# Sharing the rounding of the normalised activations between ScalarE and VectorE, reordering the first weight group's rounding, and an early square root before the final norm

A Trainium2 kernel in raw Bass, reviewed for correctness before it was run.

## The reference

~~~python
import math, functools
import jax, jax.numpy as jnp
from jax import lax
import numpy as np
D_MODEL = 1024
BATCH = 1
SEQ = 256
DEPTH = 1
CHUNK = 64
DN_HEADS = 8
DN_HEAD_DIM = 64
DN_WIDTH = DN_HEADS * DN_HEAD_DIM
CONV_WIDTH = 4
POOL_GROUPS = 4
POOL_WINDOWS = (2, 4, 8, 16)
POOL_WIDTH = D_MODEL // 2
POOL_GROUP_DIM = POOL_WIDTH // POOL_GROUPS
N_BRANCH = 2
IN_WIDTH = 3 * DN_WIDTH + DN_WIDTH + 2 * DN_HEADS + POOL_WIDTH + N_BRANCH * D_MODEL
N_EXPERTS = 32
TOP_K = 4
D_FF = D_MODEL
SWIGLU_LIMIT = 7.0
SWIGLU_ALPHA = 1.702
NORM_EPS = 1e-6
kernel_name = "hybrid_deltanet_pool_moe_block"
def rms_norm(x, g):
    xf = x.astype(jnp.float32)
    y = xf * lax.rsqrt(jnp.mean(xf * xf, axis=-1, keepdims=True) + NORM_EPS)
    return (y * g.astype(jnp.float32)).astype(x.dtype)
def l2_normalize(t):
    return t * lax.rsqrt(jnp.sum(t * t, axis=-1, keepdims=True) + NORM_EPS)
def causal_depthwise_conv(u, w):
    K = w.shape[0]
    L = u.shape[1]
    up = jnp.pad(u, ((0, 0), (K - 1, 0), (0, 0)))
    return sum(up[:, j:j + L] * w[j] for j in range(K))
def chunked_gated_delta_rule(q, k, v, beta, g):
    B, H, L, dk = q.shape
    dv = v.shape[-1]
    n = L // CHUNK
    rs = lambda t: t.reshape(B, H, n, CHUNK, *t.shape[3:])
    q, k, v, beta, g = rs(q), rs(k), rs(v), rs(beta), rs(g)
    G = jnp.cumsum(g, axis=-1)
    causal = jnp.tril(jnp.ones((CHUNK, CHUNK), dtype=bool))
    strict = jnp.tril(jnp.ones((CHUNK, CHUNK), dtype=bool), -1)
    decay = jnp.exp(jnp.where(causal, G[..., :, None] - G[..., None, :], -jnp.inf))
    kk = jnp.einsum('bhncd,bhned->bhnce', k, k)
    A = jnp.where(strict, beta[..., :, None] * kk * decay, 0.0)
    eye = jnp.eye(CHUNK, dtype=jnp.float32)
    T = lax.linalg.triangular_solve(eye + A, jnp.broadcast_to(eye, A.shape),
                                    left_side=True, lower=True)
    eG = jnp.exp(G)
    W = jnp.einsum('bhnce,bhned->bhncd', T, k * (beta * eG)[..., None])
    U = jnp.einsum('bhnce,bhned->bhncd', T, v * beta[..., None])
    qk = jnp.einsum('bhncd,bhned->bhnce', q, k) * decay
    qg = q * eG[..., None]
    kd = k * jnp.exp(G[..., -1:] - G)[..., None]
    glast = jnp.exp(G[..., -1])
    def step(S, inp):
        Wc, Uc, qkc, qgc, kdc, gc = inp
        v_new = Uc - jnp.einsum('bhcd,bhdv->bhcv', Wc, S)
        o = jnp.einsum('bhcd,bhdv->bhcv', qgc, S) + jnp.einsum('bhce,bhev->bhcv', qkc, v_new)
        S = S * gc[..., None, None] + jnp.einsum('bhcd,bhcv->bhdv', kdc, v_new)
        return S, o
    xs = tuple(jnp.moveaxis(t, 2, 0) for t in (W, U, qk, qg, kd, glast))
    S0 = jnp.zeros((B, H, dk, dv), jnp.float32)
    _, o = lax.scan(step, S0, xs)
    return jnp.moveaxis(o, 0, 2).reshape(B, H, L, dv)
def trailing_mean(u, w):
    L = u.shape[1]
    cs = jnp.cumsum(u.astype(jnp.float32), axis=1)
    cs = jnp.pad(cs, ((0, 0), (w, 0), (0, 0)))
    window_sum = cs[:, w:] - cs[:, :L]
    count = jnp.minimum(jnp.arange(L) + 1, w).astype(jnp.float32)
    return (window_sum / count[None, :, None]).astype(u.dtype)
def multiscale_pool(u, pool_w, pool_scale):
    B, L, _ = u.shape
    ug = u.reshape(B, L, POOL_GROUPS, POOL_GROUP_DIM)
    pooled = jnp.stack([trailing_mean(ug[:, :, i], POOL_WINDOWS[i]) for i in range(POOL_GROUPS)],
                       axis=2) - ug
    y = jnp.einsum('blgc,gcd->blgd', pooled, pool_w)
    return y.reshape(B, L, POOL_WIDTH) * pool_scale
def moe_ffn(h, w_router, b_router, w_gate_up, b_gate_up, w_down, b_down):
    B, L, D = h.shape
    t = h.reshape(B * L, D)
    logits = (t @ w_router + b_router).astype(jnp.float32)
    top_v, top_i = lax.top_k(logits, TOP_K)
    top_w = jax.nn.softmax(top_v, axis=-1)
    comb = jnp.sum(jax.nn.one_hot(top_i, N_EXPERTS, dtype=jnp.float32) * top_w[..., None],
                   axis=1).astype(h.dtype)
    y = jnp.zeros_like(t)
    for e in range(N_EXPERTS):
        gu = t @ w_gate_up[e] + b_gate_up[e]
        gate, up = gu[:, :D_FF], gu[:, D_FF:]
        gate = jnp.minimum(gate, SWIGLU_LIMIT)
        up = jnp.clip(up, -SWIGLU_LIMIT, SWIGLU_LIMIT)
        act = gate * jax.nn.sigmoid(SWIGLU_ALPHA * gate) * (up + 1.0)
        y = y + comb[:, e:e + 1] * (act @ w_down[e] + b_down[e])
    return y.reshape(B, L, D)
def setup_inputs(seed: int = 0) -> dict:
    key = jax.random.key(seed)
    ks = jax.random.split(key, 24)
    f32 = jnp.float32
    nrm = lambda k, shape, s: jax.random.normal(k, shape, f32) * s
    dt = jnp.exp(jax.random.uniform(ks[4], (DEPTH, DN_HEADS), f32,
                                    math.log(1e-3), math.log(1e-1)))
    return {
        "x": jax.random.normal(ks[0], (BATCH, SEQ, D_MODEL), f32),
        "g_mix": 1.0 + nrm(ks[1], (DEPTH, D_MODEL), 0.02),
        "w_in": nrm(ks[2], (DEPTH, D_MODEL, IN_WIDTH), D_MODEL ** -0.5),
        "conv_w": nrm(ks[3], (DEPTH, CONV_WIDTH, 3 * DN_WIDTH), CONV_WIDTH ** -0.5),
        "a_log": jnp.log(jax.random.uniform(ks[5], (DEPTH, DN_HEADS), f32, 1.0, 16.0)),
        "dt_bias": dt + jnp.log(-jnp.expm1(-dt)),
        "dn_norm": 1.0 + nrm(ks[6], (DEPTH, DN_HEAD_DIM), 0.02),
        "w_up_a": nrm(ks[7], (DEPTH, DN_WIDTH, D_MODEL), DN_WIDTH ** -0.5),
        "pool_w": nrm(ks[8], (DEPTH, POOL_GROUPS, POOL_GROUP_DIM, POOL_GROUP_DIM), POOL_GROUP_DIM ** -0.5),
        "pool_scale": 1.0 + nrm(ks[9], (DEPTH, POOL_WIDTH), 0.02),
        "w_up_b": nrm(ks[10], (DEPTH, POOL_WIDTH, D_MODEL), POOL_WIDTH ** -0.5),
        "w_out": nrm(ks[11], (DEPTH, D_MODEL, D_MODEL), D_MODEL ** -0.5),
        "g_ffn": 1.0 + nrm(ks[12], (DEPTH, D_MODEL), 0.02),
        "w_router": nrm(ks[13], (DEPTH, D_MODEL, N_EXPERTS), D_MODEL ** -0.5),
        "b_router": nrm(ks[14], (DEPTH, N_EXPERTS), 0.01),
        "w_gate_up": nrm(ks[15], (DEPTH, N_EXPERTS, D_MODEL, 2 * D_FF), D_MODEL ** -0.5),
        "b_gate_up": nrm(ks[16], (DEPTH, N_EXPERTS, 2 * D_FF), 0.01),
        "w_down": nrm(ks[17], (DEPTH, N_EXPERTS, D_FF, D_MODEL), D_FF ** -0.5),
        "b_down": nrm(ks[18], (DEPTH, N_EXPERTS, D_MODEL), 0.01),
        "g_final": 1.0 + nrm(ks[19], (D_MODEL,), 0.02),
    }
def reference(x, g_mix, w_in, conv_w, a_log, dt_bias, dn_norm, w_up_a, pool_w, pool_scale,
              w_up_b, w_out, g_ffn, w_router, b_router, w_gate_up, b_gate_up, w_down, b_down,
              g_final):
    f32 = jnp.float32
    B, L, D = x.shape
    sizes = [3 * DN_WIDTH, DN_WIDTH, DN_HEADS, DN_HEADS, POOL_WIDTH]
    split_idx = [int(s) for s in np.cumsum(sizes)]
    for l in range(DEPTH):
        h = rms_norm(x, g_mix[l])
        p = h @ w_in[l]
        qkv, z, b_raw, a_raw, u, gates = jnp.split(p, split_idx, axis=-1)
        qkv = jax.nn.silu(causal_depthwise_conv(qkv, conv_w[l]))
        q, k, v = jnp.split(qkv, 3, axis=-1)
        heads = lambda t: t.reshape(B, L, DN_HEADS, DN_HEAD_DIM).transpose(0, 2, 1, 3).astype(f32)
        q = l2_normalize(heads(q)) * (DN_HEAD_DIM ** -0.5)
        k = l2_normalize(heads(k))
        v = heads(v)
        beta = jax.nn.sigmoid(b_raw.astype(f32)).transpose(0, 2, 1)
        g = (-jnp.exp(a_log[l].astype(f32))
             * jax.nn.softplus(a_raw.astype(f32) + dt_bias[l].astype(f32))).transpose(0, 2, 1)
        o = chunked_gated_delta_rule(q, k, v, beta, g).transpose(0, 2, 1, 3)
        o = rms_norm(o, dn_norm[l]) * jax.nn.silu(z.reshape(B, L, DN_HEADS, DN_HEAD_DIM).astype(f32))
        y_a = o.reshape(B, L, DN_WIDTH).astype(x.dtype) @ w_up_a[l]
        y_b = multiscale_pool(u, pool_w[l], pool_scale[l]) @ w_up_b[l]
        gate_a, gate_b = jnp.split(jax.nn.sigmoid(gates), N_BRANCH, axis=-1)
        x = x + (gate_a * y_a + gate_b * y_b) @ w_out[l]
        x = x + moe_ffn(rms_norm(x, g_ffn[l]), w_router[l], b_router[l], w_gate_up[l],
                        b_gate_up[l], w_down[l], b_down[l])
    return rms_norm(x, g_final)
_drawn_inputs = setup_inputs
def setup_inputs(seed=0):
    import zlib
    import numpy as np
    out = dict(_drawn_inputs(seed))
    spreads = {}
    factors = {'dn_norm': 2.827,
     'b_gate_up': 8.0,
     'b_down': 24.017,
     'g_final': 23.0,
     'pool_scale': 3.717,
     'b_router': 3.071}
    for name, (base, spread) in spreads.items():
        noise = np.random.default_rng([zlib.crc32(name.encode()), seed]).standard_normal(out[name].shape)
        drawn = base * np.exp(spread * noise) if base else spread * noise
        out[name] = __import__('jax').numpy.asarray(drawn.astype(out[name].dtype))
    for name, factor in factors.items():
        out[name] = (out[name] * factor).astype(out[name].dtype)
    return out
~~~

## The kernel before

This version passed the check below.

Parts that the change does not touch are left out, as marked.

~~~python
from contextlib import ExitStack
import concourse.bass as bass
import numpy as np
from concourse import mybir
F32 = mybir.dt.float32
F32R = mybir.dt.float32r
I32 = mybir.dt.int32
ALU = mybir.AluOpType
ACT = mybir.ActivationFunctionType
AX = mybir.AxisListType
P = 128
D = 1024
L = 256
TT = L // P
KD = D // P
HEADS, HD = 8, 64
HP = HEADS // 2
C = 64
NCH = L // C
SLOTS = HP * NCH
HALF = SLOTS // 2
DN = HEADS * HD
TAPS = 4
POOLS = (2, 4, 8, 16)
UPAD = 16
E = 32
TOP_K = 4
F = D
LIMIT, ALPHA = 7.0, 1.702
EPS = 1e-6
CAP = 64
ROUNDS = L // CAP
UNIT = 2 * D
GU_UNITS = KD
WD_UNITS = F // P // 2
UNITS = GU_UNITS + WD_UNITS
RING = 16
BATCH = 4
GROUP = 4
assert GROUP * UNITS % RING == 0 and E % GROUP == 0
LEVELS = (2, 4, 8, 16, 32)
# ... lines 42 to 48 left out
NCONST = _at
# ... lines 50 to 54 left out
NPARAM = _at
MARK, GONE = -3.2e38, -3.3e38
def const_table():
    t = np.zeros((P, NCONST), np.float32)
    p = np.arange(P)[:, None]
    j = np.arange(P)[None, :]
    e = np.arange(C)[None, :]
    r, c = p // C, p % C
    def put(name, value):
# ... lines 64 to 78 left out
    for hp in range(HP):
        a, at = CONSTS["head_sum"][0] + hp * HEADS, CONSTS["head_row"][0] + hp * P
        t[:, a:a + HEADS] = np.arange(HEADS)[None, :] == 2 * hp + r
        t[:, at:at + P] = p == 2 * hp + j // C
    tok = np.arange(UPAD)
    put("inv", np.concatenate([1.0 / np.minimum(tok + 1, w) for w in POOLS])[None, :])
    return t
K0, Q0, V0, Z0, BA0, U0, GA0 = DN, 0, 2 * DN, 3 * DN, 4 * DN, 4 * DN + 16, 4 * DN + 16 + D // 2
GB0 = GA0 + D
GROUPS = ([("k", K0), ("k", K0 + 256), ("q", Q0), ("q", Q0 + 256), ("v", V0), ("v", V0 + 256),
           ("u", U0), ("u", U0 + 256)] + [("gb", GB0 + 256 * i) for i in range(4)]
          + [("z", Z0), ("z", Z0 + 256)] + [("ga", GA0 + 256 * i) for i in range(4)])
W_SLOTS = 4
POOL_GROUPS = 8
WUSE = ([("in", g) for g in range(len(GROUPS))] + [("pool", 0), ("pool", 1)]
        + [("ub", i) for i in range(4)] + [("ua", i) for i in range(4)]
        + [("wo", i) for i in range(4)])
W_ON_DVE = ("ub", "ua", "wo")
# ... lines 97 to 100 left out
JOBS = ([(n, h) for n in ("KT", "VT", "KK", "KQ", "AT") for h in (0, 1)]
# ... lines 102 to 108 left out
JOB = {j: n for n, j in enumerate(JOBS)}
def schedule():
    blocks = iter([("in", g, b) for g in range(6, len(GROUPS)) for b in range(2)]
                  + [("pool", i, 1) for i in range(2)] + [("ub", i, 1) for i in range(4)])
    order = []
    def jobs(*names):
        order.extend(("job",) + n for n in names)
    def filler(count=1):
        order.extend(b for b in [next(blocks, None) for _ in range(count)] if b)
    filler()
    order.append(("qsum",))
# ... lines 120 to 151 left out
ORDER = schedule()
# ... lines 153 to 156 left out
def build_program(nc, x, consts, params, w_in, pool_w, w_up_a, w_up_b, w_out, w_router,
                  w_gate_up, b_gate_up, w_down, b_down, g_final, out):
    with ExitStack() as ctx:
        below = GU_UNITS * UNIT
        with nc.sbuf_tensor("below_rounded", [P, below], F32):
            with nc.sbuf_tensor("rounded", [P, WD_UNITS * UNIT + (2 + 4 + 8 + 2) * D], F32R) as rounded:
                pass
        place, used = {}, [-below]
        def sb(name, shape, dt=F32):
            place[name] = used[0]
            used[0] += -(-int(np.prod(shape[1:])) // 8) * 8
            return ctx.enter_context(nc.sbuf_tensor(name, shape, dt))
        def rounded_at(name, first, size):
            return rounded[:, place[name] + first:place[name] + first + size]
        def sem(name):
            return ctx.enter_context(nc.semaphore(name))
        ps = ctx.enter_context(nc.psum_tensor("ps", [P, 8, 512], F32))
# ... lines 174 to 190 left out
        CP = 4 + L
# ... lines 192 to 200 left out
        LT = [slots(o), slots(0)]
        AT, N = slots(SLOTS * C), slots(2 * SLOTS * C)
# ... lines 203 to 207 left out
        w_lo = [k_rows(rounded_at(name, first, 2 * D)) for name, first in (
            ("wring", 0), ("wring", 2 * D), ("ring", (GU_UNITS + 1) * UNIT),
            ("ring", (GU_UNITS + 3) * UNIT))]
        hT_hi, hT_lo = k_rows(rounded_at("hT", 0, 2 * D)), k_rows(rounded_at("ring", GU_UNITS * UNIT, 2 * D))
        h_full = k_rows(ring[:, GU_UNITS + 2, :])
        wout_hi = k_rows(rounded_at("ring", GU_UNITS * UNIT, KD * D))
        wout_lo = k_rows(rounded_at("wout", 0, KD * D))
        mix_hi, mix_lo = hT_hi, k_rows(rounded_at("mo", 0, 2 * D))
        poolw = wout[:, 6, 0:4 * P].rearrange("p (g n) -> p g n", g=4)
        w_ba = k_rows(wout[:, 6, 4 * P:5 * P])
        WT, U = A, AT
# ... lines 219 to 241 left out
        NPOS = ROUNDS * E + 1
# ... lines 243 to 249 left out
        b_gu = wf[0:1, 0:2 * F]
        b_dn = wf[0:E, 2 * F:3 * F]
        gfin = wf[:, 3 * F:4 * F]
        def cc(name):
            a, w = CONSTS[name]
            return cst[:, a:a + w]
        def pp(name):
            a, w = PARAMS[name]
            return par[:, a:a + w]
        ident, ones, ones_blk, tri, eye = cc("ident"), cc("ones"), cc("ones_blk"), cc("tri"), cc("eye")
        head_sum, head_row = cc("head_sum"), cc("head_row")
        inv_rows = sm[0:HEADS, 256:512]
        ssx, rstd = sm[:, 0:2], sm[:, 2:4]
        half_ss = sm[:, 6:8]
        eps_c = sm[:, 5:6]
        av, ab, sp_, gtok, beta_t = (sm[:, 16 + 16 * i:32 + 16 * i].rearrange("p (t h) -> p t h", t=TT)
                                     for i in range(5))
        ea = sm[:, 96:104]
        colG, colB, colL, eG, bEG, kdf, egl = (sm[:, 112 + 16 * i:128 + 16 * i] for i in range(7))
        x_landed = [sem(f"x_landed{t}") for t in range(TT)]
        tables_landed = sem("tables_landed")
        small_landed = sem("small_landed")
        w_landed = [sem(f"w_landed{s}") for s in range(W_SLOTS)]
        upa_landed, upb_landed = sem("upa_landed"), sem("upb_landed")
        wout_landed = [sem(f"wout_landed{h}") for h in range(2)]
        late_landed = sem("late_landed")
        out_landed = sem("out_landed")
        pads_zeroed = sem("pads_zeroed")
        ss_ready, var_sqrt, rstd_ready = sem("ss_ready"), sem("var_sqrt"), sem("rstd_ready")
        h_hi_ready, h_split = sem("h_hi_ready"), sem("h_split")
        w_hi_ready, w_lo_pool, w_lo_dve = sem("w_hi_ready"), sem("w_lo_pool"), sem("w_lo_dve")
        wout_hi_ready, wout_lo_pool, wout_lo_dve = sem("wout_hi_ready"), sem("wout_lo_pool"), sem("wout_lo_dve")
        wout_used = sem("wout_used")
        mix_hi_ready, mix_lo_ready = sem("mix_hi_ready"), sem("mix_lo_ready")
        xn_ready, xT_done, hT_ready = sem("xn_ready"), sem("xT_done"), sem("hT_ready")
        w_done, w_act, w_dve = sem("w_done"), sem("w_act"), sem("w_dve")
        conv_ready, sig_ready, silu_ready = sem("conv_ready"), sem("sig_ready"), sem("silu_ready")
        sq_ready, sumsq_done, norm_sqrt, normed = (sem("sq_ready"), sem("sumsq_done"),
                                                   sem("norm_sqrt"), sem("normed"))
        ba_done, ba_read, sp_exp, decay_act = sem("ba_done"), sem("ba_read"), sem("sp_exp"), sem("decay_act")
        g_ready, cols_done, cols_ready, cols_exp, cols_all = (sem("g_ready"), sem("cols_done"),
                                                              sem("cols_ready"), sem("cols_exp"), sem("cols_all"))
        rows_done, rows_exp, rows_diff, f_exp, f_ready = (sem("rows_done"), sem("rows_exp"),
                                                          sem("rows_diff"), sem("f_exp"), sem("f_ready"))
        dn_pe, dn_dve, dn_act = sem("dn_pe"), sem("dn_dve"), sem("dn_act")
        tok_scaled, lt_ready = sem("tok_scaled"), sem("lt_ready")
        base_ready, base_t_ready = sem("base_ready"), sem("base_t_ready")
        qg_ready, s_ready = sem("qg_ready"), sem("s_ready")
        z_ready, pooled_ready, pool_step = sem("z_ready"), sem("pooled_ready"), sem("pool_step")
        inv_ready, norms_spread, o_ready = sem("inv_ready"), sem("norms_spread"), sem("o_ready")
        mix_ready, x1_ready, xn2_ready = sem("mix_ready"), sem("x1_ready"), sem("xn2_ready")
        x2T_done, h2T_ready, logits_done = sem("x2T_done"), sem("h2T_ready"), sem("logits_done")
        soft_in, soft_exp, mask_ready, count_done, route_ready = (
            sem("soft_in"), sem("soft_exp"), sem("mask_ready"), sem("count_done"), sem("route_ready"))
        combT_done, combT_ready, zero_ready = sem("combT_done"), sem("combT_ready"), sem("zero_ready")
        flag_ready = sem("flag_ready")
        dve_step = sem("dve_step")
        act_step = sem("act_step")
        unit_landed = [sem(f"unit_landed{s}") for s in range(RING)]
# ... lines 309 to 334 left out
        def low_part(eng, g, ready):
            for b in range(2):
                eng.wait_ge(w_hi_ready, 2 * g + b + 1)
                c = slice(b * P, (b + 1) * P)
                eng.tensor_tensor(w_lo[g % W_SLOTS][:, :, c], wslot[g % W_SLOTS][:, :, c],
                                  w_hi[g % 2][:, :, c].bitcast(F32), ALU.subtract).then_inc(ready, 1)
# ... lines 341 to 427 left out
        def _(pe):
# ... lines 429 to 434 left out
            def project(g, b):
# ... lines 436 to 439 left out
                for k in range(KD):
                    pe.matmul(o_, hi[:, k], hT_hi[:, k, :], start=k == 0, stop=False)
                if g < POOL_GROUPS:
                    pe.wait_ge(w_lo_pool, 2 * g + b + 1)
                else:
                    pe.wait_ge(w_lo_dve, 2 * (g - POOL_GROUPS) + b + 1)
                for k in range(KD):
                    pe.matmul(o_, lo[:, k], hT_hi[:, k, :], start=False, stop=False)
                if (g, b) == (0, 0):
                    pe.wait_ge(h_split, 4)
                for k in range(KD):
                    mm = pe.matmul(o_, hi[:, k], hT_lo[:, k, :], start=False, stop=k == KD - 1)
                if b == 1:
                    mm.then_inc(w_done, 1)
            def job(name, h):
# ... lines 455 to 459 left out
                if name in ("WS", "O", "DS"):
# ... lines 461 to 472 left out
                    for hp in range(HP):
                        for q in range(2):
                            r = slice(q * C, (q + 1) * C)
                            o_ = banks[q][:, hp * C:(hp + 1) * C]
                            if name == "WS":
# ... lines 478 to 507 left out
                        after_job(pe, (f"NT{int(level) // 2}", h))
                if name in ("WT", "U"):
                    after_job(pe, ("NT32", h))
                    pe.wait_ge(tok_scaled, 3 * (h + 1))
                for s in range(HALF):
                    sl = h * HALF + s
                    hp, n = sl // NCH, sl % NCH
                    tok = slice(n * C, (n + 1) * C)
                    for q in range(2):
                        r = slice(q * C, (q + 1) * C)
                        lt = LT[LEVELS.index(int(level)) % 2] if name[0] == "M" else None
                        a, b = {
                            "KT": lambda: (kT[r, hp, tok], eye[r]), "VT": lambda: (vT[r, hp, tok], eye[r]),
                            "KK": lambda: (kT[r, hp, tok], kT[r, hp, tok]),
                            "KQ": lambda: (kT[r, hp, tok], qT[r, hp, tok]),
                            "AT": lambda: (A[r, sl], eye[r]), "M": lambda: (lt[r, sl], T[r, sl]),
                            "TN": lambda: (TTm[r, sl], N[r, sl]), "NT": lambda: (N[r, sl], TTm[r, sl]),
                            "WT": lambda: (Kb[r, sl], TTm[r, sl]), "U": lambda: (TTm[r, sl], vtok[r, sl]),
                        }[name.rstrip("0123456789")]()
                        mm = pe.matmul(banks[q][:, s * C:(s + 1) * C], a, b, start=True, stop=True)
                mm.then_inc(dn_pe, 1)
            pe.wait_ge(tables_landed, 32)
            for t in range(TT):
                pe.wait_ge(xn_ready, t + 1)
                for k in range(KD):
                    mm = pe.transpose(ps[:, 2 + 2 * t + k // 4, (k % 4) * P:(k % 4 + 1) * P],
                                      xn[:, t, k * P:(k + 1) * P], ident)
                    if k % 4 == 3:
                        mm.then_inc(xT_done, 1)
            pe.wait_ge(h_hi_ready, 4)
            def group(g):
                project(g, 0)
                project(g, 1)
            def sums_of_squares(i):
                pe.wait_ge(sq_ready, i + 1)
                if i:
                    pe.wait_ge(norm_sqrt, i)
                for hp in range(HP):
                    mm = pe.matmul(ps[0:HEADS, 7, 0:L], head_sum[:, hp * HEADS:(hp + 1) * HEADS],
                                   sq[:, hp], start=hp == 0, stop=hp == HP - 1)
                mm.then_inc(sumsq_done, 1)
            def spread_norms(i):
                pe.wait_ge(inv_ready, i + 1)
                if i == 1:
                    pe.wait_ge(normed, HP)
                for hp in range(HP):
                    mm = pe.matmul(ps[:, (2, 2, 6)[i] + hp // 2, (hp % 2) * L:(hp % 2 + 1) * L],
                                   head_row[0:HEADS, hp * P:(hp + 1) * P], inv_rows, start=True, stop=True)
                mm.then_inc(norms_spread, 1)
            group(0)
            pe.wait_ge(small_landed, 48)
            for t in range(TT):
                for k in range(KD):
                    mm = pe.matmul(ps[:, 6, t * 16:t * 16 + 16], h_full[:, k, t * P:(t + 1) * P], w_ba[:, k],
                                   start=k == 0, stop=k == KD - 1)
            mm.then_inc(ba_done, 1)
            group(1)
            group(2)
            group(3)
# ... lines 567 to 629 left out
            def mix_out(i):
                t, c = i // 2, i % 2
                bank = bank_free("wo", i)
                o_, rows, cols = ps[:, bank, :], slice(t * P, (t + 1) * P), slice(c * 512, (c + 1) * 512)
                def low_weights(start):
                    for k in range(KD):
# ... lines 636 to 712 left out
            def scatter():
                for t in range(TT):
                    for c in range(2):
                        r = slice(c * CAP, (c + 1) * CAP)
                        mm = pe.matmul(y(t, c), ctS[r, t * P:(t + 1) * P], outS[r, :],
                                       start=False, stop=False, skip_group_check=True)
                    mm.then_inc(scattered, 1)
            def start_gate_up(i, chunks=range(4)):
                pe.wait_ge(bias_landed, 16 * (i + 1))
                for a in chunks:
                    r = slice((a % 2) * CAP, (a % 2 + 1) * CAP)
                    mm = pe.matmul(ps[r, a // 2, :], ones[0:1, 0:CAP], b_gu[:, a * 512:(a + 1) * 512],
                                   start=True, stop=False)
# ... lines 726 to 739 left out
            def expert(g, m, first=False, more=True):
# ... lines 741 to 744 left out
                for k in range(GU_UNITS):
                    n = UNITS * m + k
                    wait_units(g, n, k, BATCH if more else 1)
                    for a in range(4):
                        r = slice((a % 2) * CAP, (a % 2 + 1) * CAP)
                        mm = pe.matmul(ps[r, a // 2, :], xe[:, k, :], unit_slot(n)[:, a * 512:(a + 1) * 512],
                                       start=False, stop=k == GU_UNITS - 1)
# ... lines 752 to 814 left out
        def _(dve):
# ... lines 816 to 819 left out
                dve.wait_ge(dve_step, steps[0])
            def add_scaled(o_, a, s, b, o0=ALU.mult, o1=ALU.add):
                return dve.scalar_tensor_tensor(out=o_, in0=a, scalar=s, in1=b, op0=o0, op1=o1)
            dve.memset(eps_c, EPS).then_inc(zero_ready, 1)
            junk = zT.rearrange("p b n -> p (b n)")
            def square_sum(v, o_):
                return dve.tensor_tensor_reduce(out=junk[:, 0:v.shape[1]], in0=v, in1=v, scale=1.0, scalar=0.0,
                                                op0=ALU.mult, op1=ALU.add, accum_out=o_)
            def mean_square(t):
                step(square_sum(xs[:, t], ssx[:, t:t + 1]))
                dve.tensor_scalar(ssx[:, t:t + 1], ssx[:, t:t + 1], 1.0 / D, EPS, ALU.mult, ALU.add).then_inc(
                    ss_ready, 1)
            def scale_rows(n, t, o_, ready):
                dve.wait_ge(var_sqrt, n + 1)
                step(dve.reciprocal(rstd[:, t:t + 1], rstd[:, t:t + 1]))
                dve.tensor_scalar(o_[:, t], xs[:, t], rstd[:, t:t + 1], None, ALU.mult).then_inc(ready, 1)
            for t in range(TT):
                dve.wait_ge(x_landed[t], 16)
                mean_square(t)
            for t in range(TT):
                scale_rows(t, t, xn, xn_ready)
            dve.wait_ge(tables_landed, 32)
            for t in range(TT):
                for h in range(2):
                    dve.wait_ge(xT_done, 2 * t + h + 1)
                    dve.tensor_tensor(
                        h_full[:, 4 * h:4 * h + 4, t * P:(t + 1) * P],
                        ps[:, 2 + 2 * t + h, :].rearrange("p (k n) -> p k n", k=4),
                        bc(pp("gmix")[:, 4 * h:4 * h + 4], P), ALU.mult).then_inc(hT_ready, 1)
            for t in range(TT):
                for h in range(2):
                    dve.wait_ge(h_hi_ready, 2 * t + h + 1)
                    part = (slice(None), slice(4 * h, 4 * h + 4), slice(t * P, (t + 1) * P))
                    dve.tensor_tensor(hT_lo[part], h_full[part], hT_hi[part].bitcast(F32),
                                      ALU.subtract).then_inc(h_split, 1)
            conv = pp("conv").rearrange("p (b j) -> p b j", b=12)
            def convolve(g):
                dve.wait_ge(w_act, g + 1)
                if g == 0:
                    dve.wait_ge(pads_zeroed, 1)
                for b in (2 * g, 2 * g + 1):
                    step(dve.tensor_scalar(cq[:, b], cpad[:, b, 1:1 + L], conv[:, b, 0:1], None, ALU.mult))
                    for j in range(1, TAPS):
                        ins = add_scaled(cq[:, b], cpad[:, b, 1 + j:1 + j + L], conv[:, b, j:j + 1], cq[:, b])
                        if j < TAPS - 1:
                            step(ins)
                    ins.then_inc(conv_ready, 1)
            def silu(g):
                dve.wait_ge(sig_ready, g + 1)
                dve.tensor_tensor(cq[:, 2 * g:2 * g + 2], cq[:, 2 * g:2 * g + 2], sg, ALU.mult).then_inc(
                    silu_ready, 1)
            def invert_norms(i):
                dve.wait_ge(norm_sqrt, i + 1)
                dve.reciprocal(inv_rows, inv_rows).then_inc(inv_ready, 1)
            def spread(i, hp):
                return ps[:, (2, 2, 6)[i] + hp // 2, (hp % 2) * L:(hp % 2 + 1) * L]
            def normalise(i):
                dve.wait_ge(norms_spread, i + 1)
                for hp in range(HP):
                    v = (kT, qT)[i][:, hp]
                    add_scaled(v, v, (1.0, HD ** -0.5)[i], spread(i, hp), ALU.mult, ALU.mult).then_inc(normed, 1)
# ... lines 881 to 909 left out
            step(dve.tensor_tensor(diff, flat_banks(4, C),
                                   bc(colG, C), ALU.subtract))
            dve.tensor_scalar(F2, diff, 0.0, None, ALU.min).then_inc(rows_diff, 1)
            dve.tensor_scalar(F1, diff, 0.0, None, ALU.max).then_inc(rows_diff, 1)
            silu(4)
            convolve(5)
# ... lines 916 to 918 left out
            def empty(name, h):
# ... lines 920 to 930 left out
                elif kind in ("WS", "DS"):
                    for q in range(2):
                        r = slice(q * C, (q + 1) * C)
                        v = banks[q][:, 0:HP * C].rearrange("p (s n) -> p s n", n=C)
                        if kind == "WS":
# ... lines 936 to 945 left out
                else:
                    if kind == "KK":
                        dve.wait_ge(f_ready, 2)
                    for q in range(2):
                        r = slice(q * C, (q + 1) * C)
                        sl = slice(h * HALF, (h + 1) * HALF)
                        v = banks[q].rearrange("p (s n) -> p s n", n=C)
                        if kind == "M":
# ... lines 954 to 998 left out
            def mix_low(i):
                dve.wait_ge(mix_hi_ready, i + 1)
                c = slice(2 * i, 2 * i + 2)
                dve.tensor_tensor(mix_lo[:, c], gates[:, 0, c], mix_hi[:, c].bitcast(F32),
                                  ALU.subtract).then_inc(mix_lo_ready, 1)
# ... lines 1004 to 1012 left out
            def add_mixer(i):
# ... lines 1014 to 1020 left out
                if c == 1:
                    step(dve.tensor_tensor(ssx[:, t:t + 1], half_ss[:, 0:1], half_ss[:, 1:2], ALU.add))
                    dve.tensor_scalar(ssx[:, t:t + 1], ssx[:, t:t + 1], 1.0 / D, EPS, ALU.mult, ALU.add).then_inc(
                        ss_ready, 1)
            def empty_turned(t):
# ... lines 1026 to 1049 left out
            def build_sel(i):
                for t in range(TT):
                    ins = dve.tensor_scalar(sel[:, t], cc("iota")[:, 0:CAP], pos[:, t, bass.ds(i, 1)], None,
                                            ALU.is_equal)
                ins.then_inc(sel_ready, 1)
# ... lines 1055 to 1059 left out
            for t in range(TT):
# ... lines 1061 to 1063 left out
                step(dve.max(out=top[:, t], in_=logit[:, t, 0:E]))
                dve.tensor_scalar(soft[:, t], logit[:, t, 0:E], top[:, t, 0:1], None, ALU.subtract).then_inc(soft_in, 1)
                step(dve.tensor_copy(top[:, t, TOP_K:8], rt[:, 484:488]))
                step(dve.match_replace(out=left[:, t], in_to_replace=top[:, t], in_values=logit[:, t],
# ... lines 1068 to 1075 left out
            for t in range(TT):
                step(dve.tensor_scalar(comb[:, t, 0:ROUNDS * E].rearrange("p (r e) -> p r e", r=ROUNDS),
                                       rep(soft[:, t], ROUNDS), den[:, t:t + 1], None, ALU.mult))
            dve.wait_ge(count_done, 1)
            step(add_scaled(where, ps[:, 2, 0:TT * E].rearrange("p (t e) -> p t e", t=TT), 1.0, mask,
                            ALU.add, ALU.mult))
            for r in range(ROUNDS):
                ins = dve.tensor_scalar(pos[:, :, r * E:(r + 1) * E], where, -1.0 - r * CAP, None, ALU.add)
                if r == 0:
                    step(ins)
# ... lines 1086 to 1099 left out
            def expert(i, more=True):
# ... lines 1101 to 1103 left out
                dve.wait_ge(unit_used, UNITS * i + GU_UNITS)
                dve.tensor_scalar(gmin, ps[:, 0, :], LIMIT, None, ALU.min).then_inc(gmin_ready, 1)
                dve.tensor_scalar(act_t, ps[:, 1, :], LIMIT, -LIMIT, ALU.min, ALU.max).then_inc(gu_read, 1)
                dve.wait_ge(gu_read, i + 1)
# ... lines 1108 to 1121 left out
                expert(i)
            expert(E - 1, more=False)
            over = dve.value_load(flag[0:1, 0:1], min_val=0, max_val=L)
            with dve.If(over > CAP):
                dve.wait_ge(ct_done, E)
                first_expert(E)
                with dve.Fori(E, ROUNDS * E - 1) as i:
                    expert(i)
                expert(ROUNDS * E - 1, more=False)
                dve.wait_ge(scattered, TT * (ROUNDS * E + 1))
            for t in range(TT):
                dve.wait_ge(scattered, TT * E + t + 1)
                v = xs[:, t].rearrange("p (c n) -> p c n", c=2)
                dve.tensor_tensor(v, v, ps[:, 4 + 2 * t:6 + 2 * t, :], ALU.add).then_inc(y_ready, 1)
            for t in range(TT):
                dve.wait_ge(f_sqrt, t + 1)
                step(dve.reciprocal(rstd[:, t:t + 1], rstd[:, t:t + 1]))
                add_scaled(xn2[:, t], xs[:, t], rstd[:, t:t + 1], gfin, ALU.mult, ALU.mult).then_inc(fin_ready, 1)
        @block.scalar
        def _(act):
            fn = act.activation
            def copy(o_, i_):
                return act.copy(o_, i_)
            act.wait_ge(zero_ready, 1)
            def root(n, t):
                act.wait_ge(ss_ready, n + 1)
                fn(rstd[:, t:t + 1], ssx[:, t:t + 1], ACT.Sqrt).then_inc(var_sqrt, 1)
            root(0, 0)
            root(1, 1)
            def high_part(g):
                if g >= 2:
                    act.wait_ge(w_done, wuse("in", g - 2)[0] + 1)
                act.wait_ge(w_landed[g % W_SLOTS], 16 * (g // W_SLOTS + 1))
                for b in range(2):
                    c = slice(b * P, (b + 1) * P)
                    copy(w_hi[g % 2][:, :, c], wslot[g % W_SLOTS][:, :, c]).then_inc(w_hi_ready, 1)
            high_part(0)
            for t in range(TT):
                for h in range(2):
                    act.wait_ge(hT_ready, 2 * t + h + 1)
                    part = (slice(None), slice(4 * h, 4 * h + 4), slice(t * P, (t + 1) * P))
                    copy(hT_hi[part], h_full[part]).then_inc(h_hi_ready, 1)
            high_part(1)
            def to_conv(g):
                act.wait_ge(w_done, g + 1)
                copy(cpad[:, 2 * g:2 * g + 2, 4:], ps[:, g % 2, :].rearrange("p (b n) -> p b n", b=2)).then_inc(
                    w_act, 1)
            def sigmoid(g):
                act.wait_ge(conv_ready, 2 * g + 2)
                act.wait_ge(silu_ready, g)
                fn(sg, cq[:, 2 * g:2 * g + 2], ACT.Sigmoid).then_inc(sig_ready, 1)
            def square(i):
                act.wait_ge(silu_ready, 2 * i + 2)
                if i:
                    act.wait_ge(sumsq_done, i)
                fn(sq, (kT, qT)[i], ACT.Square).then_inc(sq_ready, 1)
            def norm_root(i, scale=1.0):
                act.wait_ge(sumsq_done, i + 1)
                if i:
                    act.wait_ge(norms_spread, i)
                fn(inv_rows, ps[0:HEADS, 7, 0:L], ACT.Sqrt, bias=eps_c[0:HEADS], scale=scale).then_inc(norm_sqrt, 1)
            to_conv(0)
            high_part(2)
            act.wait_ge(ba_read, 1)
            act.wait_ge(tables_landed, 32)
            fn(ab, ab, ACT.Exp, scale=-1.0).then_inc(act_step, 1)
            fn(ea, pp("alog"), ACT.Exp)
            act.wait_ge(act_step, 1)
            fn(ab, ab, ACT.Ln, bias=1.0).then_inc(sp_exp, 1)
            fn(beta_t, ps[:, 6, 0:32].rearrange("p (t n) -> p t n", t=TT)[:, :, 0:HEADS],
               ACT.Sigmoid).then_inc(decay_act, 1)
            to_conv(1)
            high_part(3)
            sigmoid(0)
            sigmoid(1)
            square(0)
            to_conv(2)
            high_part(4)
            act.wait_ge(cols_ready, 2)
            fn(eG, colG, ACT.Exp)
            fn(kdf, kdf, ACT.Exp)
            fn(egl, colL, ACT.Exp).then_inc(cols_exp, 1)
            sigmoid(2)
            to_conv(3)
            high_part(5)
            sigmoid(3)
            square(1)
            to_conv(4)
            high_part(6)
            norm_root(0)
            act.wait_ge(rows_diff, 1)
            fn(egr, flat_banks(4, C), ACT.Exp).then_inc(rows_exp, 1)
            fn(F2, F2, ACT.Exp).then_inc(f_exp, 1)
            act.wait_ge(rows_diff, 2)
            fn(F1, F1, ACT.Exp, scale=-1.0).then_inc(f_exp, 1)
            sigmoid(4)
            to_conv(5)
            high_part(7)
            sigmoid(5)
            dest = {"KT": ktok, "VT": vtok, "AT": AT, "TN": T, "NT": TTm, "WT": WT, "U": U}
            for what, *which in ORDER:
                if what == "job" and on_act(tuple(which)):
# ... lines 1224 to 1229 left out
                    if kind == "O":
                        ins = copy(oT[C:P, :, h * C:(h + 1) * C],
                                   bank[:, 0:HP * C].rearrange("p (s n) -> p s n", n=C))
                    else:
                        ins = copy(dest[kind][C:P, h * HALF:(h + 1) * HALF],
                                   bank.rearrange("p (s n) -> p s n", n=C))
                    ins.then_inc(dn_act, 1)
                elif what == "in" and which[1] == 1:
# ... lines 1238 to 1243 left out
                    if kind == "u":
                        ins = copy(ub[:, 0, at:at + 2, UPAD:], v)
                    elif kind == "z":
                        copy(zT[:, at:at + 2], v)
                        after_job(act, ("KK", 1))
                        ins = fn(zsig[:, at:at + 2], v, ACT.Sigmoid)
                    else:
                        ins = fn(gates[:, 1 if kind == "gb" else 0, at:at + 2], v, ACT.Sigmoid)
                    ins.then_inc(w_act, 1)
                    if g + 2 < len(GROUPS):
                        high_part(g + 2)
                elif what == "pool":
                    i = which[0]
# ... lines 1257 to 1260 left out
                    for b in range(2):
                        g = 2 * i + b
                        ins = fn(ub[:, 1, g, UPAD:], ps[:, n % 2, b * L:(b + 1) * L], ACT.Copy,
                                 scale=pp("pscale")[:, g:g + 1])
                    ins.then_inc(w_act, 1)
                elif what == "osquare":
                    act.wait_ge(dn_dve, len(JOBS))
                    act.wait_ge(dn_act, act_number(("O", NCH - 1)))
                    fn(sq, oT, ACT.Square).then_inc(sq_ready, 1)
                elif what == "qsum":
                    norm_root(1)
# ... lines 1272 to 1274 left out
            for k in range(KD):
                act.wait_ge(wout_landed[k // 4], 16)
                copy(wout_hi[:, k], wout[:, k]).then_inc(wout_hi_ready, 1)
            for i in range(4):
                act.wait_ge(mix_ready, i + 1)
                copy(mix_hi[:, 2 * i:2 * i + 2], gates[:, 0, 2 * i:2 * i + 2]).then_inc(mix_hi_ready, 1)
            root(2, 0)
            root(3, 1)
            soft = rt[:, 224:288].rearrange("p (t e) -> p t e", t=TT)
            act.wait_ge(soft_in, TT)
            fn(soft, soft, ACT.Exp).then_inc(soft_exp, 1)
            def copy_rows(i):
                act.wait_ge(gathered, i + 1)
                copy(xrows, ps[:, 3, :]).then_inc(rows_copied, 1)
            copy_rows(0)
            act.wait_ge(combT_done, 1)
            copy(combT, ps[0:E, 6, 128:128 + L]).then_inc(combT_ready, 1)
            def expert(i, more=True):
                act.wait_ge(gmin_ready, i + 1)
                fn(sig, gmin, ACT.Sigmoid, scale=ALPHA).then_inc(gate_sig, 1)
                act.wait_ge(ct_done, i + 1)
                act.wait_ge(scattered, TT * (i + 1))
                copy(ctS, ps[:, 2, 0:L]).then_inc(ct_copied, 1)
                if more:
                    copy_rows(i + 1)
                act.wait_ge(actT_done, i + 1)
                copy(actT, ps[:, 2, :]).then_inc(actT_copied, 1)
                act.wait_ge(unit_used, UNITS * (i + 1))
                copy(outS, ps[:, 3, :]).then_inc(out_copied, 1)
            with act.Fori(0, E - 1) as i:
                expert(i)
            expert(E - 1, more=False)
            act.wait_ge(flag_ready, 2)
            over = act.value_load(flag[0:1, 0:1], min_val=0, max_val=L)
            with act.If(over > CAP):
                copy_rows(E)
                with act.Fori(E, ROUNDS * E - 1) as i:
                    expert(i)
                expert(ROUNDS * E - 1, more=False)
                act.nop()
            squares = mo[:, 0:D]
            for t in range(TT):
                act.wait_ge(y_ready, t + 1)
                fn(squares, xs[:, t], ACT.Square, accum_out=ssx[:, t:t + 1]).then_inc(ssf_ready, 1)
                act.wait_ge(ssf_ready, t + 1)
                fn(rstd[:, t:t + 1], ssx[:, t:t + 1], ACT.Sqrt, bias=eps_c, scale=1.0 / D).then_inc(f_sqrt, 1)
        @block.gpsimd
        def _(pool):
            steps = [0]
            def step(ins):
                steps[0] += 1
                ins.then_inc(pool_step, 1)
                pool.wait_ge(pool_step, steps[0])
            tt = pool.tensor_tensor
            pool.memset(cpad[:, :, 0:4], 0.0).then_inc(pads_zeroed, 1)
            for g in range(POOL_GROUPS - 1):
                low_part(pool, g, w_lo_pool)
            pool.wait_ge(tables_landed, 32)
            pool.wait_ge(f_exp, 1)
            tt(F2, F2, rep(cc("upper"), SLOTS), ALU.mult).then_inc(f_ready, 1)
            pool.wait_ge(f_exp, 2)
            step(tt(F1, F1, rep(cc("lower"), SLOTS), ALU.mult))
            tt(F1, F1, bc(colB, C), ALU.mult).then_inc(f_ready, 1)
            low_part(pool, POOL_GROUPS - 1, w_lo_pool)
            step(pool.memset(ub[:, :, :, 0:UPAD], 0.0))
            pool.wait_ge(cols_all, 1)
            def scale_tokens(h):
                for o_, src, jobname, f in ((Kb, ktok, "KT", bEG), (vtok, vtok, "VT", colB), (kd, ktok, "KT", kdf)):
                    after_job(pool, (jobname, h))
                    tt(hslots(o_, h), hslots(src, h), bc(f[:, h * HALF:(h + 1) * HALF], C), ALU.mult).then_inc(
                        tok_scaled, 1)
            for n, b in enumerate(LEVELS):
# ... lines 1347 to 1368 left out
                for g in range(4):
                    s_ = (s2[:, 0], usum[:, 0], s2[:, 2], usum[:, 2])[g]
                    step(tt(s_[:, UPAD:2 * UPAD], s_[:, UPAD:2 * UPAD], inv[:, g], ALU.mult))
                    step(pool.tensor_scalar(s_[:, 2 * UPAD:], s_[:, 2 * UPAD:], 1.0 / POOLS[g], None, ALU.mult))
                    tt(u[:, g, UPAD:], s_[:, UPAD:], u[:, g, UPAD:], ALU.subtract).then_inc(pooled_ready, 1)
            for k in range(KD // 2):
                wout_low(pool, k, wout_lo_pool)
INPUTS = ("x", "consts", "params", "w_in", "pool_w", "w_up_a", "w_up_b", "w_out", "w_router",
          "w_gate_up", "b_gate_up", "w_down", "b_down", "g_final")
def kernel(**inputs):
# ... lines 1379 to 1384 left out
    parts = {
        "conv": conv.transpose(1, 0, 2).reshape(P, -1),
        "dn": np.concatenate([a["dn_norm"][0]] * 2)[:, None],
        "pscale": a["pool_scale"][0].reshape(4, P).T,
        "alog": rows(a["a_log"][0]), "dtb": rows(a["dt_bias"][0]), "brouter": rows(a["b_router"][0]),
        "gmix": a["g_mix"][0].reshape(KD, P).T, "gffn": a["g_ffn"][0].reshape(KD, P).T,
    }
    arrays = {
        "x": a["x"][0], "consts": const_table(),
        "params": np.concatenate([parts[k] for k in PARAMS], axis=1), "g_final": a["g_final"][None, :],
    }
    for name in INPUTS:
# ... lines 1397 to 1400 left out
    for name in INPUTS:
        v = np.ascontiguousarray(arrays[name])
        launch[f"in_{name}"] = v
        args.append(nc.dram_tensor(f"in_{name}", v.shape, mybir.dt.from_np(v.dtype), kind="ExternalInput").ap())
    out = nc.dram_tensor("out", (L, D), F32, kind="ExternalOutput").ap()
# ... lines 1406 to 1409 left out
~~~

## The change

The start-up path is shortened so that TensorE can begin its first projection sooner. ScalarE rounds only the first weight block, then the first token half of `hT_hi`, then the second block, while VectorE rounds the second token half of `hT_hi` itself. Each producer gets its own semaphore, `h_hi_act` or `h_hi_dve`. At the tail, a throwaway square root is issued before the wait for the expert sums, so that the activation table switch overlaps that wait.

~~~diff
--- before.py
+++ after.py
@@ -275,9 +275,9 @@
         late_landed = sem("late_landed")
         out_landed = sem("out_landed")
         pads_zeroed = sem("pads_zeroed")
         ss_ready, var_sqrt, rstd_ready = sem("ss_ready"), sem("var_sqrt"), sem("rstd_ready")
-        h_hi_ready, h_split = sem("h_hi_ready"), sem("h_split")
+        h_hi_act, h_hi_dve, h_split = sem("h_hi_act"), sem("h_hi_dve"), sem("h_split")
         w_hi_ready, w_lo_pool, w_lo_dve = sem("w_hi_ready"), sem("w_lo_pool"), sem("w_lo_dve")
         wout_hi_ready, wout_lo_pool, wout_lo_dve = sem("wout_hi_ready"), sem("wout_lo_pool"), sem("wout_lo_dve")
         wout_used = sem("wout_used")
         mix_hi_ready, mix_lo_ready = sem("mix_hi_ready"), sem("mix_lo_ready")
@@ -533,9 +533,10 @@
                     mm = pe.transpose(ps[:, 2 + 2 * t + k // 4, (k % 4) * P:(k % 4 + 1) * P],
                                       xn[:, t, k * P:(k + 1) * P], ident)
                     if k % 4 == 3:
                         mm.then_inc(xT_done, 1)
-            pe.wait_ge(h_hi_ready, 4)
+            pe.wait_ge(h_hi_act, 2)
+            pe.wait_ge(h_hi_dve, 2)
             def group(g):
                 project(g, 0)
                 project(g, 1)
             def sums_of_squares(i):
@@ -845,11 +846,15 @@
                     dve.tensor_tensor(
                         h_full[:, 4 * h:4 * h + 4, t * P:(t + 1) * P],
                         ps[:, 2 + 2 * t + h, :].rearrange("p (k n) -> p k n", k=4),
                         bc(pp("gmix")[:, 4 * h:4 * h + 4], P), ALU.mult).then_inc(hT_ready, 1)
+            for h in range(2):
+                dve.wait_ge(hT_ready, 2 + h + 1)
+                part = (slice(None), slice(4 * h, 4 * h + 4), slice(P, 2 * P))
+                dve.tensor_copy(hT_hi[part], h_full[part]).then_inc(h_hi_dve, 1)
             for t in range(TT):
                 for h in range(2):
-                    dve.wait_ge(h_hi_ready, 2 * t + h + 1)
+                    dve.wait_ge((h_hi_act, h_hi_dve)[t], h + 1)
                     part = (slice(None), slice(4 * h, 4 * h + 4), slice(t * P, (t + 1) * P))
                     dve.tensor_tensor(hT_lo[part], h_full[part], hT_hi[part].bitcast(F32),
                                       ALU.subtract).then_inc(h_split, 1)
             conv = pp("conv").rearrange("p (b j) -> p b j", b=12)
@@ -1147,21 +1152,21 @@
                 act.wait_ge(ss_ready, n + 1)
                 fn(rstd[:, t:t + 1], ssx[:, t:t + 1], ACT.Sqrt).then_inc(var_sqrt, 1)
             root(0, 0)
             root(1, 1)
-            def high_part(g):
+            def high_part(g, blocks=(0, 1)):
                 if g >= 2:
                     act.wait_ge(w_done, wuse("in", g - 2)[0] + 1)
                 act.wait_ge(w_landed[g % W_SLOTS], 16 * (g // W_SLOTS + 1))
-                for b in range(2):
+                for b in blocks:
                     c = slice(b * P, (b + 1) * P)
                     copy(w_hi[g % 2][:, :, c], wslot[g % W_SLOTS][:, :, c]).then_inc(w_hi_ready, 1)
-            high_part(0)
-            for t in range(TT):
-                for h in range(2):
-                    act.wait_ge(hT_ready, 2 * t + h + 1)
-                    part = (slice(None), slice(4 * h, 4 * h + 4), slice(t * P, (t + 1) * P))
-                    copy(hT_hi[part], h_full[part]).then_inc(h_hi_ready, 1)
+            high_part(0, (0,))
+            for h in range(2):
+                act.wait_ge(hT_ready, h + 1)
+                part = (slice(None), slice(4 * h, 4 * h + 4), slice(0, P))
+                copy(hT_hi[part], h_full[part]).then_inc(h_hi_act, 1)
+            high_part(0, (1,))
             high_part(1)
             def to_conv(g):
                 act.wait_ge(w_done, g + 1)
                 copy(cpad[:, 2 * g:2 * g + 2, 4:], ps[:, g % 2, :].rearrange("p (b n) -> p b n", b=2)).then_inc(
@@ -1312,8 +1317,9 @@
                     expert(i)
                 expert(ROUNDS * E - 1, more=False)
                 act.nop()
             squares = mo[:, 0:D]
+            fn(rstd, ssx, ACT.Sqrt)
             for t in range(TT):
                 act.wait_ge(y_ready, t + 1)
                 fn(squares, xs[:, t], ACT.Square, accum_out=ssx[:, t:t + 1]).then_inc(ssf_ready, 1)
                 act.wait_ge(ssf_ready, t + 1)
~~~

## The check

The check is the build for the chip, then a run in the instruction-level simulator with its race detector on. The run must end, and the outputs must be finite and agree with the reference within bounds. The ways it can end:

A. it passes
B. a data race: two accesses to the same memory (SBUF, PSUM or DRAM) that nothing orders, a PSUM bank conflict among them
C. a semaphore race: a wait that different increments can meet, or an increment or clear that is not ordered with a wait and can change what the wait sees
D. deadlock or hang: instructions wait on each other for ever, whether the build finds the cycle, the simulator stops, or the run times out
E. NaN or inf turns up in an output or on the way
F. wrong values: finite, but they differ from the reference by more than the check allows
G. a read of memory that was never written or still holds another tile's data, or an access out of bounds
H. the build refuses the kernel: no space, an operand or instruction that the hardware rules do not allow, or a check of the builder such as low-precision accumulation
I. the chip stops the program with an error

## The review, before the run

**Semaphore counts.** ScalarE increments `h_hi_act` twice and VectorE increments `h_hi_dve` twice. TensorE waits for 2 on each. The low-part loop waits `(h_hi_act, h_hi_dve)[t]` for `h + 1`, so it asks for 1 and 2 on each. Each semaphore has one producing engine, so no wait can be met by a foreign increment. `hT_ready` still rises only on VectorE, to 4. ScalarE waits for 1 and 2, VectorE for 3 and 4.

**hT_hi.** ScalarE writes tokens 0:128 and VectorE writes 128:256, which are disjoint strided regions. The old version already had VectorE reading one half while ScalarE could write the other.

**Same-engine read after write on VectorE.** `tensor_copy` reads `h_full` behind `dve.wait_ge(hT_ready, 2 + h + 1)`. The subtraction for `t == 1` waits on `h_hi_dve`. Both are covered.

**h_full and PSUM banks 2–5.** TensorE used to learn through `h_hi_ready >= 4` that all four `h_full` pieces were written and the transpose banks read. Now `h_hi_dve >= 2` follows all four VectorE evacuations, and `h_hi_act >= 2` covers the first half. The later `w_ba` matmuls on `h_full` therefore stay ordered.

**Weight rounding.** `w_hi_ready` still counts block 0 then block 1 of each group. Block 1 of group 0 now comes after `h_hi_act`, so TensorE needs its own `w_hi_ready` wait. `project` must already have one in its unseen head, because for later groups nothing visible before the `hi` matmuls orders them after `high_part(g)`. The low-part producers wait for `2 * g + b + 1`.

**Deadlock.** ScalarE's `hT_ready` waits depend on VectorE and the TensorE transposes, neither of which needs block 1 of group 0. GpSimd merely gets its second block later. No cycle appears.

**Earlier group 1.** `high_part(1)` used to follow `hT_ready >= 4`, and now follows only 2. ScalarE's `w_hi[1]` and GpSimd's `w_lo[1]` can therefore be written while TensorE still transposes `xn[:, 1]`. This is a race only if one of them shares bytes with `xn`. `w_lo[1]` is in `wring`; the places of `w_hi` and `xn` are not shown. `w_hi[0]` was never gated on the transposes, which suggests that the pair has storage of its own.

**Rounding.** VectorE already writes rounded-dtype tensors (`hT_lo`, `mix_lo`). The low part is computed from the value actually stored, so a small difference in rounding is compensated.

**Tail square root.** `fn(rstd, ssx, ACT.Sqrt)` reads the positive, finite FFN variances. VectorE's writes of `ssx` precede `ss_ready`, which `root(2, 0)` and `root(3, 1)` awaited. VectorE's last use of `rstd`, in `scale_rows`, precedes `soft_in`, which ScalarE awaited.

The later write of `rstd[:, t]` follows `ssf_ready`, set by a younger ScalarE instruction, so the throwaway result has landed. VectorE touches `rstd` only after `f_sqrt`.

The next `Square` overwrites `ssx[:, 0:1]` through `accum_out` behind only `y_ready`. That is a write after read on one engine with no semaphore of its own. The Trainium skill's PSUM page calls ScalarE's queue strict FIFO, and its Vector page reports stale data for a read after write, which is the opposite direction. This should be accepted.

**Build.** The shapes are unchanged, there is one more semaphore, and every visible use of `h_hi_ready` is replaced. A leftover use in unseen lines would stop the build.

**Least trusted:** the unsynchronised `ssx` write after read, then the unseen storage behind `w_hi[1]`.

A 0.72, B 0.15, C 0.02, D 0.02, E 0.01, F 0.04, G 0.01, H 0.03, I 0.00

Forecast: A

## The result

The version failed with a data race.

~~~text
RaceCondition: Single-core race (core 0)
WRITE(sm) without proper synchronization with prior op READ(sm) which is Activation instruction #295, but this WRITE is only synchronized with Activation instructions through #294.
Prior Instruction I-6422 : ACT Activation out=[dt.float32@sm_set+2:[[512, 128], [1, 2]]] in=[dt.float32@sm_set:[[512, 128], [1, 2]], 0, 1, 0] func=ActivationFunctionType.Sqrt 
Current Instruction I-6425 : ACT Activation wait:S[y_ready]>=1 out=[dt.float32@mo_set:[[6144, 128], [1, 1024]], dt.float32@sm_set:[[512, 128], [1, 1]]] in=[dt.float32@xs_set:[[2048, 128], [1, 1024]], 0, 1, 0] func=ActivationFunctionType.Square  update:S[ssf_ready]++1
~~~

## The repair

A later version passed the same check. Against the failing version:

~~~diff
--- before.py
+++ after.py
@@ -1312,19 +1312,19 @@
             act.wait_ge(flag_ready, 2)
             over = act.value_load(flag[0:1, 0:1], min_val=0, max_val=L)
             with act.If(over > CAP):
                 copy_rows(E)
                 with act.Fori(E, ROUNDS * E - 1) as i:
                     expert(i)
                 expert(ROUNDS * E - 1, more=False)
                 act.nop()
             squares = mo[:, 0:D]
-            fn(rstd, ssx, ACT.Sqrt)
+            fn(sm[:, 8:9], eps_c, ACT.Sqrt)
             for t in range(TT):
                 act.wait_ge(y_ready, t + 1)
                 fn(squares, xs[:, t], ACT.Square, accum_out=ssx[:, t:t + 1]).then_inc(ssf_ready, 1)
                 act.wait_ge(ssf_ready, t + 1)
                 fn(rstd[:, t:t + 1], ssx[:, t:t + 1], ACT.Sqrt, bias=eps_c, scale=1.0 / D).then_inc(f_sqrt, 1)
         @block.gpsimd
         def _(pool):
             steps = [0]
             def step(ins):
~~~

## Why

**The fault.** The added line `fn(rstd, ssx, ACT.Sqrt)` reads both columns of `ssx`, which is `sm[:, 0:2]`. It carries no `then_inc`, so before the next ScalarE instruction no semaphore records that this read has finished.

The next data instruction on ScalarE is `fn(squares, xs[:, t], ACT.Square, accum_out=ssx[:, t:t + 1])` in the trip `t = 0`. Through `accum_out` it writes `sm[:, 0:1]`, the first of the two columns just read. The only wait between the two is `act.wait_ge(y_ready, t + 1)`, that is `y_ready >= 1`.

**How the message comes about.** The prior instruction in the report is the Sqrt, with `sm_set` as input (two columns) and `sm_set+2` as output, which is `rstd`. The current instruction is the Square with `wait:S[y_ready]>=1` and a second output of one column at `sm_set`.

VectorE raises `y_ready` after its add of the expert sums, and that add waits on `scattered`. That chain can vouch for a ScalarE instruction only through an increment on it or on a later ScalarE instruction, as the word "through" in the message suggests. The Sqrt has none, and no ScalarE increment stands between it and the Square, so the chain cannot reach it. The checker says so: the write is synchronised through Activation instruction #294, and the read is #295. Which source line is #294 is not printed; an earlier expert-loop copy is plausible.

Program order on one engine did not satisfy the detector. It asked for a semaphore even between two neighbouring ScalarE instructions.

**The repair.** One line changes: `fn(sm[:, 8:9], eps_c, ACT.Sqrt)`. The input is now `eps_c`, `sm[:, 5:6]`. Its only write shown is the opening VectorE memset, and ScalarE awaited that through `act.wait_ge(zero_ready, 1)`. The output is `sm[:, 8:9]`. Among the visible views of `sm`, columns 0:2 are `ssx`, 2:4 `rstd`, 5 `eps_c`, 6:8 `half_ss`, and the next begin at 16. The throwaway instruction now shares only `eps_c` with what follows, and the later Sqrt merely reads that as bias. The unordered pair no longer exists, so this is a cure and not a silenced check. A Sqrt is still issued early, so the aim of an early table switch is kept.

Moving the output from `rstd` to column 8 also removes the overlap with the later `rstd` writes. The run named only the `ssx` read. Those `rstd` writes follow a wait on `ssf_ready`, raised by a younger ScalarE instruction. Whether the detector would have accepted that pair is not settled, because it stopped at the first race.

Another repair would keep the operands, add a `then_inc` to the throwaway Sqrt and wait for it on ScalarE before the Square (not run).

**What has nothing to do with it.** The split into `h_hi_act` and `h_hi_dve`, the VectorE `tensor_copy` into `hT_hi` and the `blocks` argument of `high_part` all stand unchanged in the version that passed.

## On a chip

Harm to the output is unlikely, since even a disturbed read of `ssx` would spoil only a value that no one uses: each `rstd` column is written again behind `ssf_ready` before VectorE, waiting on `f_sqrt`, reads it. The Square's running sum does not depend on that read. This rests on the code; no chip run is shown.

## The review in hindsight

The review found the exact pair and then waved it through: "That is a write after read on one engine with no semaphore of its own." It closed the point with "This should be accepted." and forecast A, with 0.15 on B.

What was assumed without checking is that strict FIFO issue and the harmless direction of the hazard also satisfy the race detector. Issue order says which instruction starts first. It is not a completion that a wait or an explicit drain proves, and for two such ScalarE instructions the check asks for the latter.

The code showed what was missing. The new Sqrt has no `then_inc`, and no ScalarE instruction with an increment stands between it and the Square, so `y_ready >= 1` could not cover it. A few lines down the same engine waits on its own increment, `act.wait_ge(ssf_ready, t + 1)`, before reading `ssx`, and earlier `act.wait_ge(act_step, 1)` stands between two ScalarE instructions on `ab`. Those guard reads after writes, but they show that in these two places the kernel does not lean on program order for dependent ScalarE instructions.

The start-up analysis held: those lines passed unchanged in the repaired version.

## What to carry to other kernels

When an instruction is added only for a side effect such as an early table load, list every byte that it reads as well as writes, and look for the next write to any of them. An instruction without an increment, and with no later increment on its own engine before the wait, is not covered by a wait on another engine's semaphore, and this race detector flagged a write after read between neighbours on one engine. Check that its input is ordered behind its producer and written by nothing later, and that its output is touched by nothing else; where that does not hold, look for an increment and a wait that order the pair.
